# A change to a kernel

A Trainium2 kernel in Tile. Each change is traced through the code before it is run; then its result is given, and at the end why.

## The inputs

From the reference program:

~~~python
D_MODEL = 1024
BATCH = 1
SEQ = 512
DEPTH = 1
CTX_LEN = 256
GRID_W = 64
D_MIX = D_MODEL
GLA_WIDTH = D_MIX // 2
GLA_HEADS = 4
GLA_DK = 64
GLA_DV = GLA_WIDTH // GLA_HEADS
GLA_QK = GLA_HEADS * GLA_DK
GLA_RANK = 16
GLA_GATE_NORM = 16.0
GLA_CHUNK = 64
S5_WIDTH = D_MIX - GLA_WIDTH
S5_CH = 16
S5_GROUPS = S5_WIDTH // S5_CH
S5_STATE = 64
N_EXPERTS = 32
TOP_K = 4
D_FF = D_MODEL
SWIGLU_ALPHA = 1.702
SWIGLU_LIMIT = 7.0
MOE_BLOCK = 128
EPS = 1e-6
IN_SPLITS = (GLA_QK, 2 * GLA_QK, 2 * GLA_QK + GLA_WIDTH, 2 * GLA_QK + 2 * GLA_WIDTH,
             2 * GLA_QK + 2 * GLA_WIDTH + 2 * GLA_RANK)
IN_COLS = IN_SPLITS[-1] + S5_WIDTH
kernel_name = "hybrid_gla_s5_moe_prefix_dit"
_first_inputs = setup_inputs
_narrow_inputs = setup_inputs
~~~

The reference program's inputs, by name, type and shape:

~~~text
x: float32 [1, 512, 1024]
c: float32 [1, 1024]
ctx: float32 [1, 256, 1024]
c_ctx: float32 [1024]
ada_w: float32 [1, 1024, 6144]
ada_b: float32 [1, 6144]
norm_mix_w: float32 [1, 1024]
w_in: float32 [1, 1024, 2080]
gla_lr_up: float32 [1, 2, 16, 256]
gla_lr_bias: float32 [1, 2, 256]
gla_norm_w: float32 [1, 128]
s5_lam_re: float32 [1, 2, 32, 64]
s5_lam_im: float32 [1, 2, 32, 64]
s5_log_dt: float32 [1, 2, 32]
s5_b_re: float32 [1, 2, 32, 64, 16]
s5_b_im: float32 [1, 2, 32, 64, 16]
s5_c_re: float32 [1, 2, 32, 16, 64]
s5_c_im: float32 [1, 2, 32, 16, 64]
s5_d: float32 [1, 512]
glu_w: float32 [1, 512, 512]
glu_b: float32 [1, 512]
w_out: float32 [1, 1024, 1024]
norm_ffn_w: float32 [1, 1024]
router_w: float32 [1, 1024, 32]
router_b: float32 [1, 32]
exp_w_gu: float32 [1, 32, 1024, 2048]
exp_b_gu: float32 [1, 32, 2048]
exp_w_down: float32 [1, 32, 1024, 1024]
exp_b_down: float32 [1, 32, 1024]
final_norm_w: float32 [1024]
~~~

## The kernel

This version passes the check below. Parts that the changes do not touch are left out, as marked.

~~~python
import math
from contextlib import ExitStack
import numpy as np
import concourse.bass as bass
import concourse.tile as tile
from concourse import mybir
from concourse._compat import with_exitstack
F32 = mybir.dt.float32
F32R = mybir.dt.float32r
BF = mybir.dt.bfloat16
I32 = mybir.dt.int32
I16 = mybir.dt.int16
U32 = mybir.dt.uint32
AF = mybir.ActivationFunctionType
OP = mybir.AluOpType
AX = mybir.AxisListType
PSUM = bass.MemoryType.PSUM
D = 1024
L = 512
LC = 256
P = 128
KT = D // P
EPS = 1e-6
# ... lines 24 to 37 left out
def raw(t, offset, dims):
    return bass.AP(tensor=t.tensor, offset=t.offset + offset, ap=[list(d) for d in dims])
@with_exitstack
def hybrid_layer_kernel(ctx, tc, I, out, tap=None, stage=99):
# ... lines 42 to 44 left out
    keep_ = ctx.enter_context(tc.tile_pool(name="keep", bufs=1))
    S = ctx.enter_context(tc.tile_pool(name="slots", bufs=1))
    dram = ctx.enter_context(tc.tile_pool(name="dram", bufs=1, space=bass.MemoryType.DRAM))
# ... lines 48 to 52 left out
    small = pro.enter_context(tc.tile_pool(name="small", bufs=2))
    V = nc.vector
    def slot(name, shape=(P, 2048), dt=F32, tag="t"):
        return S.tile(list(shape), dt, name=name, tag=tag, bufs=SLOTS[tag])
    def big(name, shape=(P, 2048), dt=F32):
        return slot(name, shape, dt, "s")
    def half(name, shape=(P, 1024), dt=F32, tag="h"):
        return (H if tag == "h" else W).tile(list(shape), dt, name=name, tag=tag, bufs=HALVES[tag])
# ... lines 61 to 64 left out
    def bank(name, tag="b"):
        return psum.tile([P, 512], F32, name=name, tag=tag, bufs=BANKS[tag])
# ... lines 67 to 83 left out
    def transpose(ps, src, k=P):
# ... lines 85 to 117 left out
    xn = [big("xn0", (P, 4, L)), big("xn1", (P, 4, L))]
# ... lines 119 to 150 left out
    for i in range(6):
        t = xt[i]
        sq = work("sq", (P, D), BF)
        ss = small.tile([P, 1], F32, name="ss")
        nc.scalar.activation(sq, t, AF.Square, accum_out=ss)
        rs = rstd(nc, small, ss, D)
# ... lines 157 to 224 left out
    V.tensor_tensor(sh, sh, sh, op=OP.mult)
    V.tensor_scalar(sh, sh, -2.0, 1.0, OP.mult, OP.add)
    V.tensor_tensor(lb[0], ea, sh, op=OP.mult)
    V.tensor_tensor(lb[1], ea, sn, op=OP.mult)
    den, t0 = t32("den"), t32("t0")
    V.tensor_tensor(den, lamr, lamr, op=OP.mult)
    V.tensor_tensor(t0, lami, lami, op=OP.mult)
    V.tensor_tensor(den, den, t0, op=OP.add)
    V.reciprocal(den, den)
    V.tensor_scalar(nn, lb[0], -1.0, None, OP.add)
    V.tensor_tensor(ff[0], nn, lamr, op=OP.mult)
    V.tensor_tensor(t0, lb[1], lami, op=OP.mult)
    V.tensor_tensor(ff[0], ff[0], t0, op=OP.add)
    V.tensor_tensor(ff[0], ff[0], den, op=OP.mult)
    V.tensor_tensor(ff[1], lb[1], lamr, op=OP.mult)
    V.tensor_tensor(t0, nn, lami, op=OP.mult)
    V.tensor_tensor(ff[1], ff[1], t0, op=OP.subtract)
    V.tensor_tensor(ff[1], ff[1], den, op=OP.mult)
# ... lines 243 to 279 left out
    def powers(r, d, rising, first, channel_first, g0=0, n=16):
# ... lines 281 to 317 left out
    def condition():
        for g in range(2):
            nc.sync.dma_start(adbs[::32, g], I["ada_b"][0, 2048 + g * 2048:4096 + g * 2048].rearrange("(q n) -> q n", q=4))
        ring = keep_.tile([P, 4, 1024], F32, name="adb2", tag="xv")
# ... lines 322 to 365 left out
    def low_rank(p):
        for m, n, src, hi, lo in sides(p):
            pl = side("pl")
            for kk in range(4):
                nc.tensor.matmul(pl[32 * kk:32 * kk + 32, :n], lrs[:, 4 * p + kk], src[:, kk], start=True, stop=True,
                                 skip_group_check=True)
# ... lines 372 to 377 left out
    def hlat(k, lo=0, n=L):
        return [t[k // 4][:, k % 4, lo:lo + n] for t in (hhi, hlo)]
    def hctx(k, lo=0, n=LC):
        return [t[2][:, k, lo:lo + n] for t in (hhi, hlo)]
    def mm3(ps, lhs, rhs, start, stop):
        for n, (a, b) in enumerate(((0, 0), (0, 1), (1, 0))):
            nc.tensor.matmul(ps, lhs[a], rhs[b], start=(start and n == 0), stop=(stop and n == 2),
                             skip_group_check=True)
    def split_parts(name, ws, scale=None, alloc=None):
        n = 2 * len(ws)
        alloc = alloc or whalf
        hi, lo = alloc(name + "_hi", (P, n, 512), F32R), alloc(name + "_lo", (P, n, 512), F32R)
# ... lines 390 to 589 left out
    def pairs(n, g0, ng):
        w, m = 16 >> n, 1 << n
        cv = vt[:, g0:g0 + ng].rearrange("p g d r (c b) -> p (g d) r c b", b=2 * m)
        first, second = cv[..., m - 1], cv[..., 2 * m - 1]
# ... lines 594 to 598 left out
        V.tensor_tensor(second, second, ta, op=OP.add)
        V.tensor_tensor(second, second, tb, op=OP.add)
# ... lines 601 to 610 left out
    def spread(d, g0, ng, first, step, swap=False):
        pos, st_ = (64 - first, -step) if d else (first, step)
# ... lines 613 to 643 left out
        V.tensor_tensor(sa, src, lr32, op=OP.mult)
        V.tensor_tensor(sb, src[:, :, :, ::-1], lx32, op=OP.mult)
        V.tensor_tensor(sa, sa, sb, op=OP.add)
        V.tensor_tensor(dst, sa, dst, op=OP.add)
    vv = slot("vv", (P, 4, L))
    vc = half("vc", (P, 2, L))
    pv = [bank(f"pvv{t}") for t in range(6)]
# ... lines 651 to 656 left out
    rw = slot("rw", (P, 4, L))
    pr_ = [bank(f"pr{t}") for t in range(4)]
# ... lines 659 to 666 left out
    V.tensor_reduce(lo1, sc.rearrange("p z h c i -> p (z h c) i")[:, :, 0:3:2], AX.XY, OP.min)
# ... lines 668 to 670 left out
    V.tensor_reduce(lof, pfl[:1, :P], AX.X, OP.min)
# ... lines 672 to 674 left out
    st0, st = st2[:, 0], st2[:, 1]
    kt_ = whalf("kt_", (P, 2, 2, 2, P))
    for z in range(2):
        pb = bank("pkt")
# ... lines 679 to 683 left out
    pst = bank("pst")
    for z in range(2):
        for hp in range(2):
            for t in range(2):
                for h2 in range(2):
                    h = hp * 2 + h2
                    nc.tensor.matmul(pst[h2 * 64:(h2 + 1) * 64, (z * 2 + hp) * P:(z * 2 + hp + 1) * P],
                                     kt_[:, z, hp, t, h2 * 64:(h2 + 1) * 64], vc[:, t, h * P:(h + 1) * P],
                                     start=(t == 0), stop=(t == 1), skip_group_check=True)
    V.tensor_copy(st0.rearrange("p z h e -> p (z h e)"), pst)
    tap("st", st0)
    sm = [whalf(f"sm{z}", (P, 2, 4, P)) for z in range(2)]
    for z in range(2):
        ktok = whalf(f"ktok{z}", (P, 2, 4, P))
        for hp in range(2):
            pb = bank("pkt2")
# ... lines 700 to 702 left out
        for hp in range(2):
            pp = bank("pp")
            for c in range(4):
                for h2 in range(2):
                    h = hp * 2 + h2
                    nc.tensor.matmul(pp[h2 * 64:(h2 + 1) * 64, c * P:(c + 1) * P],
                                     ktok[:, hp, c, h2 * 64:(h2 + 1) * 64], vv[:, c, h * P:(h + 1) * P],
                                     start=True, stop=True, skip_group_check=True)
            for n in range(4):
                c = n if z == 0 else 3 - n
                e = [se[:, z, hp, c, i:i + 1] for i in range(3)]
                prev = st if n else st0
                smv = V.tensor_scalar(sm[z][:, hp, c], prev[:, z, hp], e[0], None, OP.mult)
                if n < 3:
                    tmp = small.tile([P, P], F32, name="sttmp")
                    V.tensor_scalar(tmp, pp[:, c * P:(c + 1) * P], e[2], None, OP.mult)
                    V.scalar_tensor_tensor(st[:, z, hp], prev[:, z, hp], e[1], tmp, op0=OP.mult, op1=OP.add)
# ... lines 720 to 725 left out
    for r in range(2):
        for g2 in range(2):
            hs = slice(g2 * 64, (g2 + 1) * 64)
# ... lines 729 to 731 left out
    for j in range(2):
        cl.append([big(f"cl{j}{r}", (P, 2, 8, 8, 16)) for r in range(2)])
        for d in range(2):
# ... lines 735 to 740 left out
            if True:
# ... lines 742 to 746 left out
                eng.tensor_tensor(im, im, cd, op=OP.subtract)
    for j in range(2):
        lag = work("lag", (P, 2, 15, 16))
        pl = side("plag")
        for ti in range(2):
            for q in range(4):
                gl_, gp = ti * 4 + q, j * 8 + ti * 4 + q
                o = pl[32 * q:32 * q + 32, ti * 240:(ti + 1) * 240]
                for d in range(2):
                    for r in range(2):
# ... lines 757 to 759 left out
                        nc.tensor.matmul(dst, bd[:, r, d * 16 + gp], src, start=(r == 0), stop=(r == 1),
                                         skip_group_check=True)
                for d in range(2):
                    for r in range(2):
                        nc.tensor.matmul(o[:, 112:128], bd[:, r, d * 16 + gp], cc_[r][:, d * 16 + gp],
                                         start=(d == 0 and r == 0), stop=(d == 1 and r == 1), skip_group_check=True)
# ... lines 766 to 774 left out
    def brow_(t, j):
        nc.gpsimd.dma_start(t, raw(modd, j * D, [[0, P], [1, D]]))
    bias = bias_parts(tc, dram, I, whalf)
# ... lines 778 to 781 left out
    def space_out(j):
        for b in range(2):
            py = side("py")
            for i in range(4):
# ... lines 786 to 800 left out
                for g2 in range(2):
                    nc.tensor.matmul(o[g2 * 64:(g2 + 1) * 64], U[g2][:, gp, 0:64], TZ[j][:, gl_ * 2 + g2],
                                     start=True, stop=False, skip_group_check=True)
                for d in range(2):
                    for r in range(2):
                        nc.tensor.matmul(o, x[:, i % 2, d * 2 + r].rearrange("p g w -> p (g w)"),
                                         cl[j][r][:, d, gl_].rearrange("p k c -> p (k c)"),
                                         start=False, stop=(d == 1 and r == 1), skip_group_check=True)
# ... lines 809 to 820 left out
    def head_norm(ov):
# ... lines 822 to 824 left out
        V.tensor_reduce(so, sq_, AX.X, OP.add)
        return sq_, rstd(nc, small, so, P)
    def gla_out(ov, tp, h2):
        sq_, rs = head_norm(ov)
        V.tensor_tensor(sq_, ov, rs.rearrange("p (n o) -> p n o", o=1).to_broadcast([P, 4, P]), op=OP.mult)
# ... lines 830 to 832 left out
    gl = big("gl", (P, 4, L))
    def attend(tp):
        po = [bank(f"po{h2}") for h2 in range(2)]
        for ti in range(2):
            c = tp * 2 + ti
            for h2 in range(2):
                hs = slice(h2 * 64, (h2 + 1) * 64)
                pb = bank("psc").rearrange("p (z h t) -> p z h t", z=2, h=2)
# ... lines 841 to 850 left out
                for hp in range(2):
                    o = po[h2][:, (ti * 2 + hp) * P:(ti * 2 + hp + 1) * P]
                    h = hp * 2 + h2
                    for z in range(2):
                        nc.tensor.matmul(o, qd[z][hs, hp, c * P:(c + 1) * P], sm[z][hs, hp, c],
                                         start=(z == 0), stop=False, skip_group_check=True)
                    nc.tensor.matmul(o, pm_[:, hp], vv[:, c, h * P:(h + 1) * P],
                                     start=False, stop=True, skip_group_check=True)
# ... lines 859 to 865 left out
    nc.sync.dma_start(gsw, I["glu_w"][0].rearrange("(a p) n -> p a n", p=P))
# ... lines 867 to 869 left out
    wo = I["w_out"][0].rearrange("(k p) n -> p k n", p=P)
    def out_weights(n, part, alloc):
        return load_split(f"wo{n}{part}", wo[:, part * 4:part * 4 + 4, n * 512:(n + 1) * 512], alloc=alloc)
    def apart(name, *a):
        return (big if name.endswith("hi") else slot)(name, *a)
# ... lines 875 to 878 left out
    with tc.If(is_steep > 0):
        vd = dram.tile([L, L], F32, name="vd")
        god = dram.tile([2, L, L], F32, name="god")
        nc.scalar.dma_start(vd.rearrange("(t p) n -> p t n", p=P), vv)
        V.tensor_copy(st.rearrange("p z h e -> p (z h e)"), st0.rearrange("p z h e -> p (z h e)"))
        hsel = small.tile([P, 2], F32, name="hsel", bufs=1)
        V.tensor_reduce(hsel, ident.rearrange("p (h e) -> p h e", h=2), AX.X, OP.add)
        with tc.For_i(0, L) as i:
            for z in range(2):
                tok = i if z == 0 else (L - 1) - i
                cq = small.tile([P, 8, 1], F32, name="cq")
                with nc.allow_non_contiguous_dma(reason="one token of feature rows"):
                    nc.scalar.dma_start(cq, gq[:, :, bass.ds(tok, 1)])
# ... lines 892 to 894 left out
                vrow = vd[bass.ds(tok, 1)].rearrange("o (h g e) -> o h g e", g=2, e=P)
# ... lines 896 to 898 left out
                for hp in range(2):
                    V.tensor_scalar(vb[:, hp], vb[:, hp], cq[:, 2 + hp], None, OP.mult)
                    V.scalar_tensor_tensor(st[:, z, hp], st[:, z, hp], aq[:, hp], vb[:, hp], op0=OP.mult, op1=OP.add)
                    V.tensor_scalar(tq[:, hp], st[:, z, hp], cq[:, hp], None, OP.mult)
                pg = bank("pgo")
# ... lines 904 to 906 left out
                orow = god[z, bass.ds(tok, 1)].rearrange("o (h g e) -> (o g) h e", g=2, e=P)
                nc.scalar.dma_start(orow, og)
        for t in range(4):
# ... lines 910 to 914 left out
            so, rs = head_norm(ov)
            V.tensor_tensor(ov, ov, rs.rearrange("p (n o) -> p n o", o=1).to_broadcast([P, 4, P]), op=OP.mult)
# ... lines 917 to 922 left out
    R = route_constants(tc, mt, io, ident)
    nc.sync.dma_start(R["bparts"][:, :2 * D], bias[0])
    nc.sync.dma_start(R["bparts"][:, 2 * D:], bias[1])
# ... lines 926 to 928 left out
    x1 = [half(f"x1{t}") for t in range(4)]
    ss2 = [small.tile([P, 2], F32, name=f"ss2{t}", bufs=1) for t in range(4)]
    sqs = []
    def mix(n, t, w, part, pm2=None):
        pm2 = bank("pmx") if part == 0 else pm2
# ... lines 934 to 937 left out
    def mixed(n, t, pm2):
        ns = slice(n * 512, (n + 1) * 512)
        mx = work("mx")
        V.tensor_tensor(mx, pm2, g1b[:, ns], op=OP.mult)
        (V if (n, t) in ((0, 3), (1, 0), (1, 3)) else nc.gpsimd).tensor_tensor(x1[t][:, ns], mx, x1[t][:, ns], op=OP.add)
        sq = work("sq2", (P, 512), BF)
        sqs.append(nc.scalar.activation(sq, x1[t][:, ns], AF.Square, accum_out=ss2[t][:, n:n + 1]))
    glh, gll = big("glh", (P, 4, L), F32R), big("gll", (P, 4, L), F32R)
    lhs[0] = glh, gll
    for h in range(4):
        pb = bank("pgl")
# ... lines 949 to 951 left out
        V.tensor_tensor(gll[:, h], pb, glh[:, h].bitcast(F32), op=OP.subtract)
    pm0 = [mix(0, t, w00, 0) for t in range(4)]
    yg = slot("yg", (P, 4, L))
    yh, yl = slot("yh", (P, 4, L), F32R), slot("yl", (P, 4, L), F32R)
    for tq in range(2):
        for j in range(2):
# ... lines 958 to 961 left out
            tv = slice(tq * 256, (tq + 1) * 256)
# ... lines 963 to 966 left out
    s5h, s5l = big("s5h", (P, 4, L), F32R), big("s5l", (P, 4, L), F32R)
# ... lines 968 to 978 left out
    h2d = dram.tile([L, D], F32, name="h2d")
    acc = dram.tile([L, D], F32, name="acc")
    for t in range(4):
        nc.sync.dma_start(x1[t], I["x"][0, t * P:(t + 1) * P])
    A2, B2 = half("A2"), half("B2")
# ... lines 984 to 986 left out
    nc.gpsimd.dma_start(nfw, raw(I["norm_ffn_w"], 0, [[0, P], [1, D]]))
    V.scalar_tensor_tensor(A2, A2, 1.0, nfw, op0=OP.add, op1=OP.mult)
    rwt = small.tile([P, KT, 32], F32, name="rwt", bufs=1)
    nc.gpsimd.dma_start(rwt, I["router_w"][0].rearrange("(k p) e -> p k e", p=P))
    rbb = small.tile([P, 32], F32, name="rbb", bufs=1)
    nc.gpsimd.dma_start(rbb, raw(I["router_b"], 0, [[0, P], [1, 32]]))
# ... lines 993 to 996 left out
    def marks_():
        return small.tile([P, NE, 4], F32, name="oh", bufs=1)
    nt = [{} for t in range(4)]
    def begun(t):
        nt[t]["m0"] = small.tile([P, 1], F32, name=f"m0{t}", bufs=1)
        V.tensor_scalar(nt[t]["m0"], ss2[t][:, 0:1], 1.0 / D, EPS, OP.mult, OP.add)
    def stat(t):
        ms, rt = [small.tile([P, 1], F32, name=name) for name in ("ms", "rt")]
        V.scalar_tensor_tensor(ms, ss2[t][:, 1:2], 1.0 / D, nt[t]["m0"], op0=OP.mult, op1=OP.add)
        nc.scalar.activation(rt, ms, AF.Sqrt)
        nt[t]["root"] = ms, rt
    def norm(t):
        ms, rt = nt[t]["root"]
        r0, e = [small.tile([P, 1], F32, name=name) for name in ("r0", "e")]
        V.reciprocal(r0, rt)
        V.scalar_tensor_tensor(e, r0, ms, r0, op0=OP.mult, op1=OP.mult)
        V.tensor_scalar(e, e, -0.5, 1.5, OP.mult, OP.add)
        nt[t]["rs"] = small.tile([P, 1], F32, name="rs")
        V.tensor_tensor(nt[t]["rs"], r0, e, op=OP.mult)
    def scale(t):
        nt[t]["h2"] = whalf("h2")
        V.scalar_tensor_tensor(nt[t]["h2"], x1[t], nt[t]["rs"], A2, op0=OP.mult, op1=OP.mult)
    def shift(t):
        h2 = nt[t]["h2"]
        for j in range(2):
            js = slice(j * 512, (j + 1) * 512)
            (V if j and t != 1 else nc.gpsimd).tensor_tensor(h2[:, js], h2[:, js], B2[:, js], op=OP.add)
        R["h2"] = nc.sync.dma_start(h2d[t * P:(t + 1) * P], h2)
    def turned(t):
        nt[t]["h2T"] = h2T = whalf("h2T", (P, KT, P))
        for j in range(2):
            pb = bank("ph2")
# ... lines 1029 to 1032 left out
    V.tensor_reduce(four, ident.rearrange("p (g c) -> p c g", c=32), AX.X, OP.add)
    def partial(t):
        nt[t]["plo"] = plo = side("plo")
        for k in range(KT):
            q = k % 4
            nc.tensor.matmul(plo[32 * q:32 * q + 32, :P], rwt[:, k], nt[t]["h2T"][:, k], start=(k < 4), stop=(k >= 4),
                             skip_group_check=True)
        nt[t]["lgp"] = lgp = small.tile([P, P], F32, name="lgp")
        nc.scalar.activation(lgp, plo[:, :P], AF.Copy)
    def logits(t):
        nc.tensor.matmul(nt[t]["plo"][:, P:P + 32], nt[t]["lgp"], four, start=True, stop=True, skip_group_check=True)
# ... lines 1044 to 1057 left out
    stat(0)
    norm(0)
# ... lines 1060 to 1062 left out
    stat(1)
    mixed(1, 2, pm1[2])
    norm(1)
    scale(1)
    stat(2)
    shift(1)
    turned(0)
    norm(2)
    mixed(1, 3, pm1[3])
    scale(2)
    stat(3)
# ... lines 1074 to 1076 left out
    norm(3)
# ... lines 1078 to 1098 left out
    moe_phase(ctx, tc, I, out, slot, half, dram, transpose, R, x1, h2d, acc, modd)
ORD = ("PE", "DVE", "Activation")
MAIN = 64
REST = 32
CAP = MAIN + REST
NE = 32
# ... lines 1105 to 1108 left out
PIECES = (4, 4, 4)
def route_constants(tc, mt, io, ident):
    nc = tc.nc
    V = nc.vector
    at = [0]
    def carve(shape, dt=F32):
        n = math.prod(shape[1:])
        w = n // 2 if dt in (BF, I16) else n
        o = mt[:shape[0], at[0]:at[0] + w]
        at[0] += w
        assert at[0] <= mt.shape[1]
# ... lines 1120 to 1128 left out
    R = {}
    R["bparts"] = carve([3 * NE, 3 * D], BF)
# ... lines 1131 to 1142 left out
    iota(tv[:, :, :, 0], [[P, 4], [0, NE]], -L, 0)
    iota(tv[:, :, :, 1], [[0, 4], [0, NE]], 0, 1)
    iot = R["iot"] = carve([P, 2, P])
    iota(iot[:, 0].rearrange("p (q r) -> p q r", q=2), [[0, 2], [1, MAIN]], 0, 0)
    iota(iot[:, 1].rearrange("p (q r) -> p q r", q=4), [[0, 4], [1, REST]], MAIN, 0)
# ... lines 1148 to 1152 left out
    qcol = R["qcol"] = carve([P, 2])
    V.tensor_copy(qcol[:, 0:1], qi[:, 1:2])
    V.tensor_reduce(qcol[:, 1:2], qi[:, 0:3], AX.X, OP.add)
    emod = R["emod"] = carve([P, 1])
    V.scalar_tensor_tensor(emod, qcol[:, 1:2], -32.0, pid, op0=OP.mult, op1=OP.add)
# ... lines 1158 to 1160 left out
    V.scalar_tensor_tensor(qcol, mul, float(L), qcol, op0=OP.mult, op1=OP.add)
    R["eqe"] = carve([P, NE])
    V.tensor_reduce(R["eqe"], ident.rearrange("p (q e) -> p e q", e=32), AX.X, OP.add)
    R["uno"] = carve([P, NE])
    nc.gpsimd.memset(R["uno"], 1.0)
    R["tok"] = carve([P, L], I16)
    nc.gpsimd.iota(R["tok"], pattern=[[1, L]], base=-L, channel_multiplier=0)
    return R
def bias_parts(tc, dram, I, whalf):
    nc = tc.nc
    names = (("exp_b_gu", 2 * D), ("exp_b_down", D))
    parts = [dram.tile([3 * NE, w], BF, name=f"parts_{name}") for name, w in names]
    brow = whalf("brow", (P, 3 * D // 4))
    c0 = 0
    for name, w in names:
        nc.sync.dma_start(brow[:, c0:c0 + w // 4], I[name][0].rearrange("e (q n) -> (e q) n", q=4))
        c0 += w // 4
    for j in range(3):
        part = whalf(f"part{j}", (P, 3 * D // 4), BF)
        nc.scalar.activation(part, brow, AF.Copy)
        if j < 2:
            nc.gpsimd.tensor_tensor(brow, brow, part, op=OP.subtract)
# ... lines 1183 to 1187 left out
def marks(nc, R, oh, t):
    nc.vector.tensor_tensor(oh, R["ie"].rearrange("p (e o) -> p e o", o=1).to_broadcast([P, NE, 4]),
                            R["ix"][:, t:t + 1].to_broadcast([P, NE, 4]), op=OP.is_equal)
def choose(tc, R, t, marks_):
    V = tc.nc.vector
# ... lines 1193 to 1195 left out
    oh = marks_()
    marks(tc.nc, R, oh, t)
    V.tensor_reduce(R["mask"][:, t], oh, AX.X, OP.add)
    V.tensor_copy(R["mb"][:, t], R["mask"][:, t])
def places(tc, R, bank):
    nc = tc.nc
    V = nc.vector
    mb, mask, one, posm = [R[k] for k in ("mb", "mask", "one", "posm")]
    pp = bank("tab")
    nc.tensor.matmul(pp[:, :P], R["tri"], mb.rearrange("p t e -> p (t e)"), start=True, stop=False, skip_group_check=True)
    for t in range(3):
        for u in range(t + 1, 4):
            nc.tensor.matmul(pp[:, u * NE:(u + 1) * NE], one, mb[:, t], start=False, stop=(t == 2), skip_group_check=True)
    V.scalar_tensor_tensor(posm, pp[:, :P].rearrange("p (t e) -> p t e", e=NE), 1.0, mask, op0=OP.add, op1=OP.mult)
    V.tensor_scalar(posm, posm, -1.0, None, OP.add)
    ph = bank("tab")
# ... lines 1212 to 1215 left out
def gates(tc, R, marks_):
    nc = tc.nc
    V = nc.vector
    v8, e4, es, tv = [R[k] for k in ("v8", "e4", "es", "tv")]
    V.tensor_tensor(e4, v8[:, :, 0:4], v8[:, :, 0:1].to_broadcast([P, 4, 4]), op=OP.subtract)
    nc.scalar.activation(e4, e4, AF.Exp)
    V.tensor_reduce(es.rearrange("p t o -> p (t o)"), e4, AX.X, OP.add)
    V.reciprocal(es, es)
    V.tensor_tensor(e4, e4, es.to_broadcast([P, 4, 4]), op=OP.mult)
    gate = R["gate"]
    for t in range(4):
        oh = marks_()
        marks(nc, R, oh, t)
        V.tensor_tensor(oh, oh, e4[:, t:t + 1].to_broadcast([P, NE, 4]), op=OP.mult)
        V.tensor_reduce(gate[:, t], oh, AX.X, OP.add)
    for j in range(3):
        V.tensor_copy(tv[:, :, :, 2 + j], gate)
        if j < 2:
            V.tensor_tensor(gate, gate, tv[:, :, :, 2 + j], op=OP.subtract)
def moe_phase(ctx, tc, I, out, slot, half, dram, transpose, R, x1, h2d, acc, modd):
    nc = tc.nc
    V = nc.vector
    psum = ctx.enter_context(tc.tile_pool(name="psm", bufs=1, space=PSUM))
    def bank(tag, bufs=1):
        return psum.tile([P, 512], F32, name=tag, tag=tag, bufs=bufs)
    rest = bank("rest")
    mc = ctx.enter_context(tc.tile_pool(name="mc", bufs=1))
    cnt, cnti, posm, tv, iot, pid, ie = [R[k] for k in ("cnt", "cnti", "posm", "tv", "iot", "pid", "ie")]
    qcol, emod, mul, bparts, eqe, uno, tok = [R[k] for k in ("qcol", "emod", "mul", "bparts", "eqe", "uno", "tok")]
    mw = ctx.enter_context(tc.tile_pool(name="mw", bufs=2))
    S2 = ctx.enter_context(tc.tile_pool(name="slots2", bufs=NSLOT2))
    turns = [0]
    def ring(name, shape=(P, 2048), dt=F32):
        order = ["s"] * SLOTS["s"] + ["t"] * SLOTS["t"] + [""] * NSLOT2
        tag = order[turns[0] % len(order)]
        turns[0] += 1
        if tag:
            return slot(name, shape, dt, tag)
        return S2.tile(list(shape), dt, name=name, tag="s")
    def iota(o, pattern, base, cm):
        nc.gpsimd.iota(o, pattern=pattern, base=base, channel_multiplier=cm, allow_small_or_imprecise_dtypes=True)
    def picks(col):
        o = mw.tile([3 * NE, MAIN], BF, name="e96")
        V.tensor_copy(o, col[:3 * NE].to_broadcast([3 * NE, MAIN]))
        return o
    g2m = mc.tile([P, 512], F32, name="g2m")
    g2r = mc.tile([P, 256], F32, name="g2r")
    for q in range(2):
        nc.scalar.dma_start(g2m[q * 64:(q + 1) * 64], raw(modd, 3 * D + q * 512, [[0, 64], [1, 512]]))
    for q in range(4):
        nc.scalar.dma_start(g2r[q * 32:(q + 1) * 32], raw(modd, 3 * D + q * 256, [[0, 32], [1, 256]]))
    acc2 = acc.rearrange("t (q n) -> (t q) n", q=2)
    acc4 = acc.rearrange("t (q n) -> (t q) n", q=4)
    h22 = h2d.rearrange("t (q n) -> (t q) n", q=2)
    h24 = h2d.rearrange("t (q n) -> (t q) n", q=4)
    xg = [mc.tile([P, 768], F32, name=f"xg{j}") for j in range(2)]
    for t in xg:
        nc.gpsimd.memset(t, 0.0)
    def up_weights(e, name):
        wg = I["exp_w_gu"][0, e]
        if not isinstance(e, int):
            wg = wg.rearrange("o d n -> (o d) n")
        gu = []
        for k in range(KT):
            t = ring(f"gu{name}_{k}")
            eng = nc.gpsimd if name == "1" and k >= GU1 else nc.sync
            with (tc.issue_after(R["gathered" if eng is nc.gpsimd else "h2"].ins) if name == "1" and k >= FREE1 else ExitStack()):
                eng.dma_start(t, wg[k * P:(k + 1) * P, :])
            gu.append(t.rearrange("p (h n) -> p h n", h=2))
        return gu
    def down_weights(e, name):
        wd = I["exp_w_down"][0, e]
        if not isinstance(e, int):
            wd = wd.rearrange("o d n -> (o d) n")
        dn = []
        for k in range(4):
            t = ring(f"dn{name}_{k}", (P, 2, D))
            nc.sync.dma_start(t, wd[2 * k * P:2 * (k + 1) * P, :].rearrange("(j p) n -> p j n", p=P))
            dn += [t[:, 0], t[:, 1]]
        return dn
    def table(pm, tve, early=False):
        shape = [P, 4, 2 * P]
        ohs = half("ohe", shape, BF) if early else mw.tile(shape, BF, name="ohs", bufs=1)
        V.tensor_tensor(ohs, iot.rearrange("p (o s) r -> p o (s r)", o=1).to_broadcast([P, 4, 2 * P]),
                        pm.to_broadcast([P, 4, 2 * P]), op=OP.is_equal)
        pi = bank("tab", 2)
        def sums(c0, c1):
            for s in range(2):
                for t in range(4):
                    nc.tensor.matmul(pi[:, s * 8 + c0:s * 8 + c1], ohs[:, t, s * P:(s + 1) * P], tve[:, t, c0:c1],
                                     start=(t == 0), stop=(t == 3))
        a = mw.tile([P, 2], F32, name="a_")
        iu = mw.tile([P, 2], U32, name="iu", bufs=6)
        gt = mw.tile([P, 2], F32, name="gt", bufs=6)
        tk = mw.tile([P, 2], F32, name="tk", bufs=6)
        def reduce(o, c0, c1):
            V.tensor_reduce(o, pi[:, :16].rearrange("p (s c) -> p s c", c=8)[:, :, c0:c1], AX.X, OP.add)
        def late():
            sums(2, 5)
            reduce(gt, 2, 5)
        sums(0, 2 if early else 5)
        reduce(tk, 0, 2)
        V.tensor_tensor(a, tk, mul, op=OP.mult)
        R["iu"] = V.tensor_tensor(iu, a, qcol, op=OP.add)
        if early:
            return iu, gt, tk, late
        reduce(gt, 2, 5)
        return iu, gt, tk
    def table_e(e, early=False):
        return table(posm[:, :, e:e + 1], tv[:, :, e], early)
    def gather(j, iu, when=None):
        x = xg[j % 2]
        for s, (src, n, c0, c1) in enumerate(((h22, 2 * L, 0, 512), (h24, 4 * L, 512, 768))):
            with (tc.If(when(nc.gpsimd)) if s and when else ExitStack()):
                last = nc.gpsimd.indirect_dma_start(out=x[:, c0:c1], out_offset=None, in_=src,
                                                    in_offset=bass.IndirectOffsetOnAxis(ap=iu[:, s:s + 1], axis=0),
                                                    bounds_check=n - 1, oob_is_err=False)
        if j == 1:
            R["gathered"] = last
        return x
    def turn(name, src):
        o = mw.tile([P, 6, P], F32, name=name, bufs=1)
        for c0, c1 in ((0, 4), (4, 6)):
            pb = bank("turn", 2)
            for i in range(c0, c1):
                transpose(pb[:, (i - c0) * P:(i - c0 + 1) * P], src[:, i * P:(i + 1) * P])
            nc.scalar.activation(o[:, c0:c1].rearrange("p b r -> p (b r)"), pb[:, :(c1 - c0) * P], AF.Copy)
        return o
    def up_main(xT, gu, e96, between, pg, k0, k1):
        for b in range(2):
            for q in range(2):
                c = q * 512 + b * 256
                if k0 == 0:
                    nc.tensor.matmul(pg[b][64 * q:64 * q + 64], e96[:, :MAIN],
                                     bparts[:, 0:2 * D].rearrange("p (h n) -> p h n", h=2)[:, :, c:c + 256],
                                     start=True, stop=False, skip_group_check=True)
        for k in range(k0, k1):
            for b in range(2):
                for q in range(2):
                    c = q * 512 + b * 256
                    nc.tensor.matmul(pg[b][64 * q:64 * q + 64], xT[:, k % 4, (k // 4) * 64:(k // 4 + 1) * 64],
                                     gu[k][:, :, c:c + 256], start=False, stop=(k == KT - 1), skip_group_check=True)
                for f in between.get(2 * k + b, ()):
                    f()
    def up_rest(pr, xT, gu, e96, k0, k1):
        for q in range(4):
            if k0 == 0:
                nc.tensor.matmul(pr[32 * q:32 * q + 32], e96[:, :REST],
                                 bparts[:, 0:2 * D].rearrange("p (h n) -> p h n", h=2)[:, :, q * 256:(q + 1) * 256],
                                 start=True, stop=False, skip_group_check=True)
        for k in range(k0, k1):
            for q in range(4):
                nc.tensor.matmul(pr[32 * q:32 * q + 32], xT[:, 4 + k % 2, (k // 2) * 32:(k // 2 + 1) * 32],
                                 gu[k][:, :, q * 256:(q + 1) * 256], start=False, stop=(k == KT - 1), skip_group_check=True)
    def act(at, pg):
        li = mw.tile([P, 256], F32, name="li")
        sg = mw.tile([P, 256], F32, name="sgm")
        V.tensor_scalar(at, pg[:, 0:256], 7.0, None, OP.min)
        nc.scalar.activation(sg, at, AF.Sigmoid, scale=1.702)
# ... lines 1375 to 1400 stand in the diff
        for q in range(2):
# ... lines 1402 to 1421 stand in the diff
        yr = mw.tile([P, 256], F32, name="yr")
        V.scalar_tensor_tensor(yr, rest[:, 0:256], gt[:, 1:2], g2r, op0=OP.mult, op1=OP.mult)
        for s, (dst, n, src) in enumerate(((acc2, 2 * L, y), (acc4, 4 * L, yr))):
# ... lines 1425 to 1437 stand in the diff
        at = mw.tile([P, 768], F32, name="at", bufs=1)
        pg = [bank(f"pg{b}") for b in range(2)]
        for j in range(pieces):
            ks = j * KT // pieces, (j + 1) * KT // pieces
            up_main(xT, gu, e96, between, pg, *ks)
            if ks[1] == KT:
                for b in range(2):
                    act(at[:, b * 256:(b + 1) * 256], pg[b])
            with (tc.If(on_pe) if when else ExitStack()):
# ... lines 1447 to 1460 stand in the diff
    x0_ = gather(0, tabs[0][0])
    with tc.issue_after(R["iu"].ins):
        tabs[1] = table_e(1, True)
        xn = gather(1, tabs[1][0])
    xT = turn("xT", x0_)
    with tc.issue_after(R["iu"].ins):
        for e in range(2):
            e96s[e] = picks(eqe[:, e:e + 1])
        V.memset(rest, 0.0)
        def marks_():
            return mw.tile([P, NE, 4], F32, name="oh", bufs=1)
        gates(tc, R, marks_)
        more = mc.tile([P, NE], F32, name="more")
        V.tensor_scalar(more, cnt, CAP + 0.5, None, OP.is_gt)
        for b in range(2, -(-L // CAP)):
            V.scalar_tensor_tensor(more, cnt, CAP * b + 0.5, more, op0=OP.is_gt, op1=OP.add)
        cme = mc.tile([P, NE], F32, name="cme")
        V.tensor_tensor_scan(cme, uno, more, 0.0, OP.mult, OP.add)
        nmore = mc.tile([1, 1], I32, name="nmore")
        V.tensor_copy(nmore, cme[0:1, NE - 1:NE])
        lst = mc.tile([P, 2], F32, name="lst")
        V.tensor_scalar(cme, cme, pid, None, OP.is_le)
        V.tensor_reduce(lst[:, 0:1], cme, AX.X, OP.add)
        V.tensor_tensor(cme, cme, more, op=OP.mult)
        V.tensor_reduce(lst[:, 1:2], cme, AX.X, OP.add)
        V.tensor_tensor(lst[:, 1:2], pid, lst[:, 1:2], op=OP.subtract)
# ... lines 1487 to 1495 stand in the diff
    ordered.enter_context(tc.manual_schedule(engines={mybir.EngineType.PE}))
# ... lines 1497 to 1503 stand in the diff
        nxt = []
        if e + 2 < NE:
            def table2():
                with (ExitStack() if e else tc.issue_after(R["iu"].ins)):
                    tabs[e + 2] = table_e(e + 2)
# ... lines 1509 to 1562 stand in the diff
            ei = mw.tile([1, 1], I32, name="ei", bufs=1)
            V.tensor_copy(ei, eb[0:1, 0:1])
            er = nc.sync.value_load(ei[0:1, 0:1], min_val=0, max_val=NE - 1)
            sel_ = mw.tile([P, NE], F32, name="sel_", bufs=1)
            V.tensor_scalar(sel_, ie, eb[:, 0:1], None, OP.is_equal)
            selv = sel_.rearrange("p (o e) -> p o e", o=1).to_broadcast([P, 4, NE])
            sm_ = mw.tile([P, 4, NE], F32, name="sm_", bufs=1)
            V.tensor_tensor(sm_, posm, selv, op=OP.mult)
            pm = mw.tile([P, 4, 1], F32, name="pm", bufs=1)
            V.tensor_reduce(pm.rearrange("p t o -> p (t o)"), sm_, AX.X, OP.add)
            V.tensor_scalar(pm, pm, eb[:, 1:2], None, OP.subtract)
            te = mw.tile([P, 4, 6], BF, name="te", bufs=1)
            for c in range(5):
                V.tensor_tensor(sm_, tv[:, :, :, c], selv, op=OP.mult)
                tf = mw.tile([P, 4], F32, name="tf", bufs=1)
                V.tensor_reduce(tf, sm_, AX.X, OP.add)
                V.tensor_copy(te[:, :, c], tf)
            ie_ = mw.tile([P, 1], F32, name="ie_", bufs=1)
            V.tensor_tensor(ie_, emod, eb[:, 0:1], op=OP.is_equal)
            e96 = picks(ie_)
# ... lines 1583 to 1602 stand in the diff
    w = ss.shape[1]
    ms = pool.tile([P, w], F32, name="ms")
    nc.vector.tensor_scalar(ms, ss, 1.0 / n, EPS, OP.mult, OP.add)
    rt = pool.tile([P, w], F32, name="rt")
    nc.scalar.activation(rt, ms, AF.Sqrt)
    return ms, rt
def rstd_inv(nc, pool, ms, rt):
    w = ms.shape[1]
    r0 = pool.tile([P, w], F32, name="r0")
    nc.vector.reciprocal(r0, rt)
    e = pool.tile([P, w], F32, name="e")
    nc.vector.tensor_tensor(e, r0, ms, op=OP.mult)
    nc.vector.tensor_tensor(e, e, r0, op=OP.mult)
    nc.vector.tensor_scalar(e, e, -0.5, 1.5, OP.mult, OP.add)
    rs = pool.tile([P, w], F32, name="rs")
    nc.vector.tensor_tensor(rs, r0, e, op=OP.mult)
    return rs
_INS = ['x', 'c', 'ctx', 'c_ctx', 'ada_w', 'ada_b', 'norm_mix_w', 'w_in', 'gla_lr_up', 'gla_lr_bias', 'gla_norm_w',
        's5_lam_re', 's5_lam_im', 's5_log_dt', 's5_b_re', 's5_b_im', 's5_c_re', 's5_c_im', 's5_d', 'glu_w', 'glu_b',
        'w_out', 'norm_ffn_w', 'router_w', 'router_b', 'exp_w_gu', 'exp_b_gu', 'exp_w_down', 'exp_b_down',
        'final_norm_w']
def kernel(**inputs):
    import concourse.bacc as bacc
    from concourse.bass_utils import run_bass_kernel_spmd
    nc = bacc.Bacc("TRN2", target_bir_lowering=False, num_devices=1)
    arrays, aps = {}, {}
    for name in _INS:
        a = np.ascontiguousarray(inputs[name])
        arrays[f"in_{name}_dram"] = a
        aps[name] = nc.dram_tensor(f"in_{name}_dram", a.shape, mybir.dt.from_np(a.dtype), kind="ExternalInput").ap()
    out = nc.dram_tensor("out_0_dram", (1, L, D), F32, kind="ExternalOutput").ap()
    with tile.TileContext(nc, schedule_with_timeline_sim=True) as tc:
        hybrid_layer_kernel(tc, aps, out)
    r = run_bass_kernel_spmd(nc, [arrays], core_ids=[0])
    return r.results[0]["out_0_dram"]
~~~

## The check

Each version is built for the chip and then run in the instruction-level simulator with its race detector on. The run must end, and the outputs must be finite and agree with the reference within bounds. A version can fail by a data race, a semaphore race, a deadlock, NaN or inf, wrong values, a read of memory that it has not written, or a refusal by the build. The simulator fills memory that was never written with NaN and refuses most reads of bytes that still belong to an earlier tile. Tile gives a tile its slot at its first write; tiles of one tag take their slots in the order in which the code first writes them, while other ready work may be reordered; a deadlock over slots is found when the kernel is built.

## Change 1, to the kernel above

~~~diff
--- before.py
+++ after.py
@@ -1375,26 +1375,26 @@
         V.tensor_scalar(li, pg[:, 256:512], 7.0, -7.0, OP.min, OP.max)
         V.scalar_tensor_tensor(at, li, 1.0, at, op0=OP.add, op1=OP.mult)
         V.tensor_tensor(at, at, sg, op=OP.mult)
-    def down_main(aT, dn, e96, tag):
-        pd = bank(tag)
-        for q in range(2):
-            nc.tensor.matmul(pd[64 * q:64 * q + 64], e96[:, :MAIN], bparts[:, 2 * D + q * 512:2 * D + (q + 1) * 512],
-                             start=True, stop=False, skip_group_check=True)
-        for k in range(KT):
+    def down_main(aT, dn, e96, pd, k0=0, k1=KT):
+        if k0 == 0:
+            for q in range(2):
+                nc.tensor.matmul(pd[64 * q:64 * q + 64], e96[:, :MAIN], bparts[:, 2 * D + q * 512:2 * D + (q + 1) * 512],
+                                 start=True, stop=False, skip_group_check=True)
+        for k in range(k0, k1):
             for q in range(2):
                 nc.tensor.matmul(pd[64 * q:64 * q + 64], aT[:, k % 4, (k // 4) * 64:(k // 4 + 1) * 64],
                                  dn[k][:, q * 512:(q + 1) * 512], start=False, stop=(k == KT - 1), skip_group_check=True)
-        return pd
-    def down_rest(pe, aT, dn, e96):
-        for q in range(4):
-            nc.tensor.matmul(pe[32 * q:32 * q + 32, 0:256], e96[:, :REST],
-                             bparts[:, 2 * D + q * 256:2 * D + (q + 1) * 256], start=True, stop=False, skip_group_check=True)
-        for k in range(KT):
+    def down_rest(pe, aT, dn, e96, k0=0, k1=KT):
+        if k0 == 0:
+            for q in range(4):
+                nc.tensor.matmul(pe[32 * q:32 * q + 32, 0:256], e96[:, :REST],
+                                 bparts[:, 2 * D + q * 256:2 * D + (q + 1) * 256], start=True, stop=False,
+                                 skip_group_check=True)
+        for k in range(k0, k1):
             for q in range(4):
                 nc.tensor.matmul(pe[32 * q:32 * q + 32, 0:256], aT[:, 4 + k % 2, (k // 2) * 32:(k // 2 + 1) * 32],
                                  dn[k][:, q * 256:(q + 1) * 256], start=False, stop=(k == KT - 1), skip_group_check=True)
-    yrm = mc.tile([P, 2, 512], F32R, name="yrm")
-    def give_main(pd, gt, tk, ohm, ym):
+    def give(pd, gt, tk, ohm, ohr, ym, yrm):
         V.tensor_scalar(ohm, tok, tk[:, 0:1], None, OP.is_equal)
         y = mw.tile([P, 512], F32, name="y")
         V.scalar_tensor_tensor(y, pd, gt[:, 0:1], g2m, op0=OP.mult, op1=OP.mult)
@@ -1402,20 +1402,14 @@
             a, b = slice(q * 64, (q + 1) * 64), slice(64 - q * 64, 128 - q * 64)
             nc.scalar.activation(ym[a, q], y[a], AF.Copy)
             V.tensor_tensor(ym[b, q], y[a], ym[a, q].bitcast(F32), op=OP.subtract)
-    def give_rest(gt, tk, p):
-        ps = slice(p * 64, (p + 1) * 64)
-        V.tensor_scalar(ohr[ps], tok[ps], tk[ps, 1:2], None, OP.is_equal)
+        V.tensor_scalar(ohr[:64], tok[:64], tk[:64, 1:2], None, OP.is_equal)
         yr = mw.tile([P, 256], F32, name="yr")
         V.scalar_tensor_tensor(yr, rest[:, 0:256], gt[:, 1:2], g2r, op0=OP.mult, op1=OP.mult)
         for q in range(4):
             src = slice(q * 32, (q + 1) * 32)
-            hi, lo = [(slice(p * 64 + j * 32, p * 64 + (j + 1) * 32), q // 2, slice((q % 2) * 256, (q % 2 + 1) * 256))
-                      for j in range(2)]
+            hi, lo = [(slice(j * 32, (j + 1) * 32), q // 2, slice((q % 2) * 256, (q % 2 + 1) * 256)) for j in range(2)]
             nc.scalar.activation(yrm[hi], yr[src], AF.Copy)
             V.tensor_tensor(yrm[lo], yr[src], yrm[hi].bitcast(F32), op=OP.subtract)
-    def give(pd, gt, tk, p):
-        give_main(pd, gt, tk, ohm, ym)
-        give_rest(gt, tk, p)
     def scatter(pd, gt, iu):
         y = mw.tile([P, 512], F32, name="y")
         V.scalar_tensor_tensor(y, pd, gt[:, 0:1], g2m, op0=OP.mult, op1=OP.mult)
@@ -1425,13 +1419,11 @@
             nc.gpsimd.indirect_dma_start(out=dst, out_offset=bass.IndirectOffsetOnAxis(ap=iu[:, s:s + 1], axis=0),
                                          in_=src, in_offset=None, bounds_check=n - 1, oob_is_err=False,
                                          compute_op=OP.add)
-    def add(i, ps, first, second, start=True):
+    def add(i, ps, ohm, ym, ohr, yrm):
         t, q = divmod(i, 2)
         ts = slice(t * P, (t + 1) * P)
-        for j, (o, y) in enumerate(first):
-            nc.tensor.matmul(ps, o[:, ts], y[:, q], start=start and j == 0, stop=not second and j + 1 == len(first))
-        if second:
-            nc.tensor.matmul(ps, ohr[:second, ts], yrm[:second, q], start=False, stop=True)
+        nc.tensor.matmul(ps, ohm[:, ts], ym[:, q], start=True, stop=False)
+        nc.tensor.matmul(ps, ohr[:64, ts], yrm[:64, q], start=False, stop=True)
         V.tensor_tensor(x1[t][:, q * 512:(q + 1) * 512], x1[t][:, q * 512:(q + 1) * 512], ps, op=OP.add)
     def up(xT, gu, e96, when=None, between={}, pieces=1):
         on_pe = when(nc.tensor) if when else None
@@ -1447,14 +1439,21 @@
                 up_rest(rest, xT, gu, e96, *ks)
         act(at[:, 512:768], rest)
         return at
-    def down(aT, dn, e96, when=None, between=None):
+    def down(aT, dn, e96, when=None):
         on_pe = when(nc.tensor) if when else None
-        pd = None if between else down_main(aT, dn, e96, "pd")
+        pd = bank("pd")
+        down_main(aT, dn, e96, pd)
         with (tc.If(on_pe) if when else ExitStack()):
             down_rest(rest, aT, dn, e96)
-        if between:
-            between()
-            pd = down_main(aT, dn, e96, "pg0")
+        return pd
+    def down_pieces(aT, dn, e96, when, tag, pieces=4):
+        on_pe = when(nc.tensor)
+        pd = bank(tag)
+        for j in range(pieces):
+            ks = j * KT // pieces, (j + 1) * KT // pieces
+            with tc.If(on_pe):
+                down_rest(rest, aT, dn, e96, *ks)
+            down_main(aT, dn, e96, pd, *ks)
         return pd
     tabs, e96s = {}, {}
     tabs[0] = table_e(0, True)
@@ -1487,9 +1486,6 @@
         V.tensor_scalar(lst[:, 1:2], lst[:, 1:2], float(CAP), float(CAP), OP.mult, OP.add)
         lstd = dram.tile([P, 2], F32, name="lstd")
         nc.scalar.dma_start(lstd, lst)
-    oh = half("oh", (P, 2, L), F32R)
-    ohm, ohr = oh[:, 0], oh[:, 1]
-    ym = half("ym", (P, 2, 512), F32R)
     for t in range(4):
         nc.scalar.dma_start(acc[t * P:(t + 1) * P], x1[t])
     ordered = ExitStack()
@@ -1497,7 +1493,7 @@
     gus = {0: up_weights(0, "0")}
     def when(e):
         return lambda eng: eng.value_load(cnti[0:1, e:e + 1], min_val=0, max_val=L) > MAIN
-    for e in range(NE):
+    for e in range(NE - 1):
         between = {}
         if e == 0:
             between[LATE0] = [tabs[i][3] for i in range(2)]
@@ -1509,54 +1505,106 @@
                 nxt.append(gather(e + 2, tabs[e + 2][0], when(e + 2)))
             between.setdefault(TAB0, []).append(table2)
         dn = down_weights(e - 1, str(e - 1)) if e else None
-        if e + 1 < NE:
-            gus[e + 1] = up_weights(e + 1, str(e + 1))
+        if e == NE - 2:
+            dnz = down_weights(e, str(e))
+        gus[e + 1] = up_weights(e + 1, str(e + 1))
         if e >= 2:
             e96s[e] = picks(eqe[:, e:e + 1])
         at = up(xT, gus.pop(e), e96s[e], when(e), between, PIECES[min(e, 2)])
-        if e + 1 < NE:
-            xT = turn("xT", xn)
+        xT = turn("xT", xn)
         if e:
             pd = down(aT, dn, e96s.pop(e - 1), when(e - 1))
         aT = turn("aT", at)
-        if 0 < e < NE - 1:
+        if e:
             iu, gt = tabs.pop(e - 1)[:2]
             scatter(pd, gt, iu)
-        elif e:
-            for t in range(4):
-                nc.gpsimd.dma_start(x1[t], acc[t * P:(t + 1) * P])
-            give(pd, *tabs.pop(e - 1)[1:3], (e - 1) % 2)
         if nxt:
             xn = nxt[0]
+    e = NE - 1
+    e96s[e] = picks(eqe[:, e:e + 1])
+    pd = down(aT, dnz, e96s.pop(e - 1), when(e - 1))
+    dn = down_weights(e, str(e))
+    iu, gt = tabs.pop(e - 1)[:2]
+    scatter(pd, gt, iu)
+    for t in range(4):
+        nc.gpsimd.dma_start(x1[t], acc[t * P:(t + 1) * P])
+    gt, tk = tabs.pop(e)[1:3]
+    own = ring("own", (P, 2, 512))
+    ohz, ohs = own[:, 0], own[:, 1]
+    V.tensor_scalar(ohz, tok, tk[:, 0:1], None, OP.is_equal)
+    V.tensor_scalar(ohs, tok, tk[:, 1:2], None, OP.is_equal)
+    fnw = half("fnw")
+    nc.sync.dma_start(fnw, raw(I["final_norm_w"], 0, [[0, P], [1, D]]))
+    at = up(xT, gus.pop(e), e96s[e], when(e), {}, PIECES[2])
     ordered.close()
     ss = mc.tile([P, 4, 2], F32, name="ssf")
     junk = mc.tile([P, 512], BF, name="junk")
     def square(i):
         t, q = divmod(i, 2)
         nc.scalar.activation(junk, x1[t][:, q * 512:(q + 1) * 512], AF.Square, accum_out=ss[:, t, q:q + 1])
-    dn = down_weights(NE - 1, str(NE - 1))
-    fnw = ring("fnw", (P, D))
-    nc.sync.dma_start(fnw, raw(I["final_norm_w"], 0, [[0, P], [1, D]]))
-    own = ring("own", (P, 4, 512), F32R)
-    ohz, ymz = own[:, 0], own[:, 2:4]
     ordered.enter_context(tc.manual_schedule(engines={getattr(mybir.EngineType, o) for o in ("PE", "DVE", "Activation")}))
-    gt, tk = tabs.pop(NE - 1)[1:3]
-    pd = down(aT, dn, e96s.pop(NE - 1), when(NE - 1), lambda: give_rest(gt, tk, 1))
+    aT = turn("aT", at)
     nc.scalar.activation(ss[:, 0, 0:1], gt[:, 0:1], AF.Sqrt)
-    tags = ("tab", "tab", "turn", "turn", "pg1", "pd", "tab", "tab")
-    def begin(i):
-        t, q = divmod(i, 2)
-        ps = bank(tags[i], 2 if tags[i][0] == "t" else 1)
-        nc.tensor.matmul(ps, ohm[:, t * P:(t + 1) * P], ym[:, q], start=True, stop=False)
-        return ps
-    pss = [begin(i) for i in range(6)]
-    give_main(pd, gt, tk, ohz, ymz)
-    for i in range(8):
-        add(i, pss[i] if i < 6 else begin(i), [(ohz, ymz)], P, False)
-        square(i)
+    pd = down_pieces(aT, dn, e96s.pop(e), when(e), "pg0")
+    y = mw.tile([P, 512], F32, name="y")
+    V.scalar_tensor_tensor(y, pd, gt[:, 0:1], g2m, op0=OP.mult, op1=OP.mult)
+    yr = mw.tile([P, 256], F32, name="yr")
+    V.scalar_tensor_tensor(yr, rest[:, 0:256], gt[:, 1:2], g2r, op0=OP.mult, op1=OP.mult)
+    tags = ("tab", "tab", "turn", "turn", "pg1", "pd", "pg0", None)
+    def sums(t):
+        ts = slice(t * P, (t + 1) * P)
+        pss = [bank(g, 2 if g[0] == "t" else 1) if g else rest for g in tags[2 * t:2 * t + 2]]
+        for q in range(2):
+            nc.tensor.matmul(pss[q], ohz[q * 64:(q + 1) * 64, ts], y[q * 64:(q + 1) * 64], start=True, stop=False,
+                             skip_group_check=True)
+        for q in range(4):
+            nc.tensor.matmul(pss[q // 2][:, (q % 2) * 256:(q % 2 + 1) * 256], ohs[q * 32:(q + 1) * 32, ts],
+                             yr[q * 32:(q + 1) * 32], start=False, stop=True, skip_group_check=True)
+        return pss
+    lt = [{} for t in range(4)]
+    def summed(t, pss):
+        for q in range(2):
+            xq = x1[t][:, q * 512:(q + 1) * 512]
+            V.tensor_tensor(xq, xq, pss[q], op=OP.add)
+            square(2 * t + q)
+    def stat(t):
+        m0, ms, rt = [mc.tile([P, 1], F32, name=f"{n}{t}") for n in ("lm", "ls", "lr")]
+        V.tensor_scalar(m0, ss[:, t, 0:1], 1.0 / D, EPS, OP.mult, OP.add)
+        V.scalar_tensor_tensor(ms, ss[:, t, 1:2], 1.0 / D, m0, op0=OP.mult, op1=OP.add)
+        nc.scalar.activation(rt, ms, AF.Sqrt)
+        lt[t] = ms, rt
+    def norm(t):
+        ms, rt = lt[t]
+        r0, e_, rs = [mc.tile([P, 1], F32, name=f"{n}{t}") for n in ("l0", "le", "lz")]
+        V.reciprocal(r0, rt)
+        V.scalar_tensor_tensor(e_, r0, ms, r0, op0=OP.mult, op1=OP.mult)
+        V.tensor_scalar(e_, e_, -0.5, 1.5, OP.mult, OP.add)
+        V.tensor_tensor(rs, r0, e_, op=OP.mult)
+        xo = ring("xo", (P, D))
+        for q in range(2):
+            qs = slice(q * 512, (q + 1) * 512)
+            V.scalar_tensor_tensor(xo[:, qs], x1[t][:, qs], rs, fnw[:, qs], op0=OP.mult, op1=OP.mult)
+            (nc.scalar if q and t == 3 else nc.sync).dma_start(out[0, t * P:(t + 1) * P, qs], xo[:, qs])
+    pss = [sums(t) for t in range(4)]
+    summed(0, pss[0])
+    summed(1, pss[1])
+    stat(0)
+    summed(2, pss[2])
+    norm(0)
+    stat(1)
+    summed(3, pss[3])
+    norm(1)
+    stat(2)
+    norm(2)
+    stat(3)
+    norm(3)
     ordered.close()
     n_more = nc.values_load(nmore[0:1, 0:1], min_val=0, max_val=P - 1)
     with tc.If(n_more > 0):
+        oh = half("oh", (P, 2, L), F32R)
+        ohm, ohr = oh[:, 0], oh[:, 1]
+        ym = ring("ym", (P, 2, 512), F32R)
+        yrm = ring("yrm", (P, 2, 512), F32R)
         with tc.For_i(0, n_more) as i:
             eb = mw.tile([P, 2], F32, name="eb", bufs=1)
             nc.sync.dma_start(eb, lstd[bass.ds(i, 1)].to_broadcast([P, 2]))
@@ -1583,20 +1631,20 @@
             iu, gt, tk = table(pm, te)
             at = up(turn("xT", gather(0, iu)), up_weights(bass.ds(er, 1), "m"), e96)
             pd = down(turn("aT", at), down_weights(bass.ds(er, 1), "m"), e96)
-            give(pd, gt, tk, 0)
+            give(pd, gt, tk, ohm, ohr, ym, yrm)
             for i in range(8):
-                add(i, bank(("tab", "turn")[i % 2], 2), [(ohm, ym)], 64)
+                add(i, bank(("tab", "turn")[i % 2], 2), ohm, ym, ohr, yrm)
         for i in range(8):
             square(i)
-    st = mc.tile([P, 4], F32, name="st")
-    V.tensor_reduce(st, ss, AX.X, OP.add)
-    rs = rstd(nc, mc, st, D)
-    for t in range(4):
-        xo = ring("xo", (P, D))
-        for q in range(2):
-            qs = slice(q * 512, (q + 1) * 512)
-            V.scalar_tensor_tensor(xo[:, qs], x1[t][:, qs], rs[:, t:t + 1], fnw[:, qs], op0=OP.mult, op1=OP.mult)
-            (nc.scalar if q else nc.sync).dma_start(out[0, t * P:(t + 1) * P, qs], xo[:, qs])
+        st = mc.tile([P, 4], F32, name="st")
+        V.tensor_reduce(st, ss, AX.X, OP.add)
+        rs = rstd(nc, mc, st, D)
+        for t in range(4):
+            xo = ring("xo", (P, D))
+            for q in range(2):
+                qs = slice(q * 512, (q + 1) * 512)
+                V.scalar_tensor_tensor(xo[:, qs], x1[t][:, qs], rs[:, t:t + 1], fnw[:, qs], op0=OP.mult, op1=OP.mult)
+                nc.sync.dma_start(out[0, t * P:(t + 1) * P, qs], xo[:, qs])
 def rstd(nc, pool, ss, n):
     return rstd_inv(nc, pool, *rstd_root(nc, pool, ss, n))
 def rstd_root(nc, pool, ss, n):
~~~

### Trace

1. The diff, in order.
- `down_main`, `down_rest`: take a range `k0,k1`; the bias matmul runs only at `k0 == 0`; `pd` is passed in.
- `give_main` and `give_rest` merge into `give`; `yrm` leaves `mc`; the rest rows always go to partitions 0:64.
- `add`: two fixed matmuls into `ps`.
- `down` always uses bank `pd`; the new `down_pieces` alternates `down_rest` (under `If`) with `down_main`.
- `oh` and `ym` leave the top level.
- The loop ends at e=30; `dnz` (4 ring tiles) is loaded at e=30; expert 30 is scattered into `acc`.
- New tail: `x1` reloaded from `acc`; `own` is F32 (P,2,512) from the ring; `fnw` comes from `half`; `up` of expert 31.
- `sums`, `summed`, `stat`, `norm`: PSUM tags tab, tab, turn, turn, pg1, pd, pg0 and `rest`; `out` is stored here.
- The `If(n_more > 0)` block allocates `oh`, `ym`, `yrm` and stores `out` again.

2. Loop bookkeeping. At e=0: `gus[1]` is loaded, no `down`. At e=15: `dn` is expert 14, `tabs[17]` is built, `tabs.pop(14)`. At e=29: `tabs[31]` and its gather are built, so `xn` holds expert 31. At e=30: `e + 2 < NE` is false, `xT = turn("xT", xn)` turns expert 31, `down` handles 29, `aT` becomes expert 30. The tail's `down(aT, dnz, e96s.pop(30), ...)` pairs `aT` 30 with `dnz` 30, and `up(xT, gus.pop(31), ...)` uses `xT` 31. Every pop finds its key.

3. Ring order. Written: gu30 (8), dn29 (4), dnz (4), gu31 (8), dn31 (4), `own`. Consumed: up30, down29, down30, up31, down31, `sums`. The weights are released in the order they were taken. `own` is written before up31 in the code; if its slot had to come from gu31 or dn31, that would need a ring of 12 or fewer. `SLOTS`, `NSLOT2` and `HALVES` are left out, so that sum cannot be formed. The printed lines show no cycle.

4. Is `x1` complete? `scatter(pd, gt, iu)` for expert 30 accumulates into `acc2` and `acc4`, views of the pool tile `acc`. `nc.gpsimd.dma_start(x1[t], acc[...])` reads that tile afterwards, so Tile places the wait. Sharing the GpSimd queue would not order them. Experts 0 to 30 reach `x1` through `acc`, and expert 31 through `sums`.

5. `down_pieces`. `ks` runs (0,2), (2,4), (4,6), (6,8). The bias matmuls carry `start=True` in piece 0 only, and `stop` falls at k=7. `rest` and the `pg0` tile are different banks, so neither group's start clears the other's written-bits. Within `rest` the four groups sit on four quadrants. The new `pg0` tile needs up31's `pg[0]` released; `act` reads it earlier in the DVE order. When expert 31 has at most 64 tokens, `rest` holds finite stale data (`V.memset(rest, 0.0)` first wrote it), `gt[:, 1:2]` is 0 for empty slots, and `yr` is 0.

6. PSUM tiles for `sums`. The pool holds rest, tab×2, turn×2, pg0, pg1, pd: 8 banks. t=0 takes both tab, t=1 both turn, t=2 pg1 and pd, t=3 a new pg0 and `rest`. The pg0 slot frees when `y` has read `pd`. `rest` is rewritten after `yr` has read it. Both DVE reads precede `summed` in the manual order, so all eight can be live with no slot cycle.

7. Values in `sums`. `iot[:, 0]` repeats 0..63 twice, so partition q·64+r of `tk[:, 0:1]` is the token of slot r, and `y` there holds columns q·512 onward. `matmul(pss[q], ohz[q*64:(q+1)*64, ts], y[q*64:(q+1)*64], start=True)` gives [128 tokens, 512] for half q. `iot[:, 1]` repeats 64..95 four times, and `yr` on quadrant q holds quarter q. It lands in `pss[q // 2]`, columns (q%2)·256. The start matmul writes all 128 partitions and all 512 columns, so the later ones accumulate. `tok` spans -512..-1 and an empty slot has `tk` 0, so it matches nothing. The arithmetic is right. Both operands are F32 with equal start partitions 0, 32, 64 or 96, which are legal tile positions.

8. Row tiles in `sums`. For t=0 TensorE issues six matmuls in a row:
- rows 0:64 into tab A; rows 64:128 into tab B. Different banks.
- q=0: rows 0:32 into tab A, columns 0:256.
- q=1: rows 32:64 into tab A, columns 256:512.
- q=2: rows 64:96 into tab B, columns 0:256.
- q=3: rows 96:128 into tab B, columns 256:512.

Do q=0 and q=1 collide? Both have K=32 and M=128, so they share a tiling mode. Their operands start at partitions 0 and 32, so they are different row tiles. Each writes all four quadrants of the same bank. The Trainium skill, "TensorE: Matmul & The Clock Gate", states that small-K matmuls in distinct row groups run concurrently, starting a few nanoseconds apart; program order of start and end does not keep them from overlapping. The Trainium skill, "PSUM — Partial Sum Buffer", states that different row tiles may not access one bank at the same time, that software must synchronise them, and that disjoint columns do not help other colliding pairs either.

9. Does any line separate them? The two matmuls are adjacent in `for q in range(4)`, with nothing between. They write disjoint columns of one tile, and Tile gives two TensorE writes queue order only. `skip_group_check=True` concerns accumulation groups and adds no wait. In the tail before the change, `begin` and `add` used full 128-row operands (`ohr[:P]`, `ohm[:, ...]`), one row tile per bank. `sums` stands outside any `If`, so the pair executes whatever the routing: twice per t, eight times in all. The conflict stands, first at t=0 between q=0 and q=1.

10. `summed`, `stat`, `norm`. `ss[:, t, q]` is written by `square(2t+q)` before `stat(t)` reads it: `summed(0)`, `summed(1)`, `stat(0)` and so on up to `summed(3)` ahead of `stat(3)`. The early `Sqrt` into `ss[:, 0, 0:1]` precedes `square(0)` on ScalarE. `lt[t]` is set before each `norm(t)`. `fnw` is loaded before its first read. Each DVE add reads one PSUM input.

11. The `If(n_more > 0)` block. `give` writes `ohm`, `ym` on both halves, `ohr[:64]` and `yrm[0:64]` for all four quarters, and `add` reads only `[:64]` of the latter two. `out` is stored a second time there; the ordering against the first stores rests on how Tile tracks `out` across the block, which the printed lines do not show. It would come after step 8 in any case.

12. Weighing. The slot questions of step 3 rest on constants that are left out and show no cycle. The second store of `out` is a possible fault, later and dependent on the data. The same-bank writes from two 32-row tiles in `sums` follow from printed lines and occur on every schedule. A refusal at build time for this pattern cannot be excluded, but nothing printed shows one. The forecast is a PSUM bank conflict in `sums(0)`, reported as a data race.

Verdict before the run: it fails with a data race (chance of passing: 17 in 100).

### Result

The version failed with a data race.

~~~text
PsumBankConflict: PSUM bank conflict (core 0): PE WRITE(tab_12544) and the earlier PE WRITE(tab_12544) both use PSUM bank 1, partitions 0-31, and nothing orders them: the earlier instruction is PE instruction #5756 and engine PE is only synchronized with PE instructions through #5753. PSUM collision: two Tensor Engine matmuls from different row tiles (stationary operands at SBUF partitions 0 and 32, tiling mode 32x128) write the same PSUM bank quadrant (partitions 0-127 and 0-127) without ordering. The PE array runs different row tiles of one tiling mode concurrently; on trn2 this is NRT error 1004 (PSUM_COLLISION) at 4 or more fp32 columns per matmul and silently wrong sums at 1-2 columns.
Prior Instruction I-12548 :  PE Matmult wait:S[DVE_49]>=1398 out=[dt.float32@tab_12544_set:[[512, 128], [1, 256]]] in=[dt.float32@yr_12542_set:[[256, 32], [1, 256]], dt.float32@own_12341_set+512:[[1024, 32], [1, 128]]] start_tensor_calc=False stop_tensor_calc=True tile_size=(32, 128) tile_position=(0, 0) 
Current Instruction I-12549 :  PE Matmult out=[dt.float32@tab_12544_set+256:[[512, 128], [1, 256]]] in=[dt.float32@yr_12542_set+8192:[[256, 32], [1, 256]], dt.float32@own_12341_set+33280:[[1024, 32], [1, 128]]] start_tensor_calc=False stop_tensor_calc=True tile_size=(32, 128) tile_position=(32, 0)  update:S[PE_49]+=4
~~~

## Trying a fix

Steps 8 and 9 found this fault. I-12548 and I-12549 are the q=0 and q=1 matmuls on `yr` at t=0, at tile positions (0, 0) and (32, 0), tiling mode 32x128, both into tab_12544, the second 256 columns further on.

~~~diff
--- before.py
+++ after.py
@@ -1549,6 +1549,10 @@
     y = mw.tile([P, 512], F32, name="y")
     V.scalar_tensor_tensor(y, pd, gt[:, 0:1], g2m, op0=OP.mult, op1=OP.mult)
-    yr = mw.tile([P, 256], F32, name="yr")
-    V.scalar_tensor_tensor(yr, rest[:, 0:256], gt[:, 1:2], g2r, op0=OP.mult, op1=OP.mult)
+    yr = mw.tile([P, 512], F32, name="y")
+    V.memset(yr, 0.0)
+    for q in range(4):
+        rq = slice(q * 32, (q + 1) * 32)
+        V.scalar_tensor_tensor(yr[rq, (q % 2) * 256:(q % 2 + 1) * 256], rest[rq, 0:256], gt[rq, 1:2], g2r[rq],
+                               op0=OP.mult, op1=OP.mult)
     tags = ("tab", "tab", "turn", "turn", "pg1", "pd", "pg0", None)
     def sums(t):
@@ -1558,7 +1562,7 @@
             nc.tensor.matmul(pss[q], ohz[q * 64:(q + 1) * 64, ts], y[q * 64:(q + 1) * 64], start=True, stop=False,
                              skip_group_check=True)
-        for q in range(4):
-            nc.tensor.matmul(pss[q // 2][:, (q % 2) * 256:(q % 2 + 1) * 256], ohs[q * 32:(q + 1) * 32, ts],
-                             yr[q * 32:(q + 1) * 32], start=False, stop=True, skip_group_check=True)
+        for q in range(2):
+            nc.tensor.matmul(pss[q], ohs[q * 64:(q + 1) * 64, ts], yr[q * 64:(q + 1) * 64], start=False, stop=True,
+                             skip_group_check=True)
         return pss
     lt = [{} for t in range(4)]
~~~

Each bank of `sums` now gets both matmuls from one 64-row tile, 0 or 64, so queue order suffices. The zeros in `yr` keep each quarter in its own 256 columns, so the sums are unchanged. `yr` takes the second slot of tag `y`, free once an earlier scatter has read it, so no space is added. What remains is the second store of `out` under `If(n_more > 0)` or a value fault the race hid. A pass is likely. Chance of passing: 80 in 100.

The patched version passed the check.

The run confirms the cause and that one 64-row tile per bank is enough; the patched version was not run on a chip. The patch cures the fault: the two tiles of `sums` write different banks and need no wait. It gives up the four 32-row tiles, and one multiply into `yr` becomes a `V.memset` and four quadrant multiplies. The printed code shows no other place to mend. The two hunks were tested together.

## Why change 1 failed

The rule comes from the Trainium skill, "PSUM — Partial Sum Buffer": different row tiles of one tiling mode may not access one bank and quadrant at the same time, and software must synchronise them. Before the change, `give_rest` packed two experts' rows into `ohr` and `yrm`, and the tail's `add` read them with `second` equal to `P`, so that one row tile served the bank. A chip would be harmed too: at 256 columns the skill page gives error 1004 (not run on a chip).

The trace in hindsight. The forecast before the first run was right. Steps 8 and 9 decided it, and they hold. The runs settle two doubts: the build did not refuse the pattern, and it found no slot deadlock (step 3), a question that rested on the left-out `SLOTS`, `NSLOT2` and `HALVES`. The second store of `out` (step 11) is untouched in the patched version, which passes; no run shows whether the `If(n_more > 0)` block executed.

To carry over. When a change issues matmuls on 32- or 64-partition slices of the operands, list each one's operand start partition, output bank and quadrants. Two different row tiles of one tiling mode that write the same bank and quadrant need separate banks or quadrants, merging into one row tile, or a wait or an explicit drain between them, even on disjoint columns.
